# A change to a kernel

A Trainium2 kernel in raw Bass. Each change is traced through the code before it is run; then its result is given, and at the end why.

## The inputs

From the reference program:

~~~python
D_MODEL = 1024
BATCH = 1
SEQ = 512
DEPTH = 2
CHUNK = 64
EPS = 1e-6
NEG_INF = -1e30
ATTN_HEADS = 8
ATTN_KV_HEADS = 2
ATTN_GROUP = ATTN_HEADS // ATTN_KV_HEADS
ATTN_HEAD_DIM = 64
ATTN_WIDTH = ATTN_HEADS * ATTN_HEAD_DIM
ATTN_KV_WIDTH = ATTN_KV_HEADS * ATTN_HEAD_DIM
WINDOW = 128
WINDOW_CHUNKS = WINDOW // CHUNK
BAND = WINDOW_CHUNKS * CHUNK
NUM_BUCKETS = 32
MAX_DISTANCE = 128
POOL_WIDTH = D_MODEL // 2
POOL_WINDOWS = (2, 4, 8, 16)
POOL_GROUPS = len(POOL_WINDOWS)
POOL_GROUP_DIM = POOL_WIDTH // POOL_GROUPS
SSM_WIDTH = D_MODEL
SSM_HEAD_DIM = 64
SSM_HEADS = SSM_WIDTH // SSM_HEAD_DIM
SSM_GROUPS = 4
SSM_HEADS_PER_GROUP = SSM_HEADS // SSM_GROUPS
SSM_STATE = 128
SSM_CONV = 4
SSM_CHUNK = CHUNK
SSM_CONV_DIM = SSM_WIDTH + 2 * SSM_GROUPS * SSM_STATE
N_BRANCHES = 3
IN_WIDTH = sum(IN_SPLITS)
kernel_name = "hybrid_gated_streaming_block"
_drawn_inputs = setup_inputs
def setup_inputs(seed: int = 0) -> dict:
    key = jax.random.key(seed)
    ks = jax.random.split(key, 24)
    f32 = jnp.float32
    def nrm(k, shape, sc):
        return jax.random.normal(k, shape, f32) * sc
    dt0 = jnp.exp(jax.random.uniform(ks[12], (DEPTH, SSM_HEADS), f32, float(np.log(1e-3)), float(np.log(1e-1))))
    return {
        'x': nrm(ks[0], (BATCH, SEQ, D_MODEL), 1.0),
        'c': nrm(ks[1], (BATCH, D_MODEL), 1.0),
        'w_ada': nrm(ks[2], (DEPTH, D_MODEL, 3 * D_MODEL), 0.5 * D_MODEL ** -0.5),
        'b_ada': nrm(ks[3], (DEPTH, 3 * D_MODEL), 0.02),
        'norm_w': 1.0 + nrm(ks[4], (DEPTH, D_MODEL), 0.02),
        'w_in': nrm(ks[5], (DEPTH, D_MODEL, IN_WIDTH), D_MODEL ** -0.5),
        'rel_bias': nrm(ks[6], (NUM_BUCKETS, ATTN_HEADS), 0.5),
        'attn_sinks': nrm(ks[7], (DEPTH, ATTN_HEADS), 1.0),
        'pool_w': nrm(ks[8], (DEPTH, POOL_GROUPS, POOL_GROUP_DIM, POOL_GROUP_DIM), POOL_GROUP_DIM ** -0.5),
        'pool_scale': 1.0 + nrm(ks[9], (DEPTH, POOL_WIDTH), 0.1),
        'conv_w': nrm(ks[10], (DEPTH, SSM_CONV, SSM_CONV_DIM), SSM_CONV ** -0.5),
        'conv_b': nrm(ks[11], (DEPTH, SSM_CONV_DIM), 0.02),
        'dt_bias': dt0 + jnp.log(-jnp.expm1(-dt0)),
        'a_log': jnp.log(jax.random.uniform(ks[13], (DEPTH, SSM_HEADS), f32, 1.0, 16.0)),
        'd_skip': 1.0 + nrm(ks[14], (DEPTH, SSM_HEADS), 0.1),
        'ssm_norm_w': 1.0 + nrm(ks[15], (DEPTH, SSM_WIDTH), 0.02),
        'w_pa': nrm(ks[16], (DEPTH, ATTN_WIDTH, D_MODEL), ATTN_WIDTH ** -0.5),
        'w_pb': nrm(ks[17], (DEPTH, POOL_WIDTH, D_MODEL), POOL_WIDTH ** -0.5),
        'w_pc': nrm(ks[18], (DEPTH, SSM_WIDTH, D_MODEL), SSM_WIDTH ** -0.5),
        'w_out': nrm(ks[19], (DEPTH, D_MODEL, D_MODEL), D_MODEL ** -0.5),
        'final_norm_w': 1.0 + nrm(ks[20], (D_MODEL,), 0.02),
    }
def setup_inputs(seed=0):
    import zlib
    import numpy as np
    out = dict(_drawn_inputs(seed))
    spreads = {}
    factors = {'norm_w': 6.944,
     'rel_bias': 4.758,
     'attn_sinks': 8.0,
     'pool_scale': 4.02,
     'conv_b': 64.0,
     'd_skip': 200.0,
     'ssm_norm_w': 192.149,
     'final_norm_w': 27.304,
     'a_log': 2.864}
    for name, (base, spread) in spreads.items():
        noise = np.random.default_rng([zlib.crc32(name.encode()), seed]).standard_normal(out[name].shape)
        drawn = base * np.exp(spread * noise) if base else spread * noise
        out[name] = __import__('jax').numpy.asarray(drawn.astype(out[name].dtype))
    for name, factor in factors.items():
        out[name] = (out[name] * factor).astype(out[name].dtype)
    return out
~~~

## The kernel

This version passes the check below. Parts that the changes do not touch are left out, as marked.

~~~python
from contextlib import ExitStack
import numpy as np
import concourse.bass as bass
from concourse import mybir
F32 = mybir.dt.float32
F32R = mybir.dt.float32r
ALU = mybir.AluOpType
ACT = mybir.ActivationFunctionType
AX_X = mybir.AxisListType.X
ds = bass.ds
P = 128
SEQ, D, DEPTH = 512, 1024, 2
CHUNK = 64
PAIR = 2 * CHUNK
PAIRS = SEQ // PAIR
KT = D // P
EPS = 1e-6
HEADS, KV, HD = 8, 2, 64
# ... lines 19 to 23 left out
BT_ = PW // P
SH, SG, SP_, SN = 16, 4, 64, 128
HPG = SH // SG
CONV = 4
CONV_DIM = D + 2 * SG * SN
CT = CONV_DIM // P
# ... lines 30 to 32 left out
COL_GL = COL_DT + SH
U_QKV, U_GA, U_Z, U_XBC, U_MIX, U_B, U_C, U_OUT, COUPLES = 0, 3, 5, 9, 17, 29, 37, 45, 49
MIX = 3
V_BADA, V_NORM, V_PSC, V_CB, V_CW, V_SNW = 0, 24, 32, 36, 52, 116
# ... lines 37 to 43 stand in the diff
    rel = np.arange(-(2 * CHUNK - 1), CHUNK)
    half = BUCKETS // 2
    n = np.abs(rel)
    exact = half // 2
# ... lines 48 to 61 left out
def build(nc, x, c, w_ada, b_ada, norm_w, w_in, rel_bias, attn_sinks, pool_w, pool_scale, conv_w, conv_b, dt_bias,
# ... lines 63 to 71 left out
    out_t = out.rearrange("b (t p) n -> (b p) t n", p=P)
    with ExitStack() as ctx:
        def sb(name, shape, dt=F32):
            return ctx.enter_context(nc.sbuf_tensor(name, shape, dt))
        def sem(name):
            return ctx.enter_context(nc.semaphore(name))
        def sem2(name):
            return [sem(f"{name}{b}") for b in range(2)]
        xT = sb("xT", [P, KT, SEQ])
        h_hi = sb("h_hi", [P, KT, SEQ], F32R)
        h_lo = sb("h_lo", [P, KT, SEQ], F32R)
# ... lines 83 to 85 left out
        w_hi = sb("w_hi", [P, 2, KT, P], F32R)
        w_lo = sb("w_lo", [P, 2, KT, P], F32R)
# ... lines 88 to 96 left out
        cols = sb("cols", [P, DEPTH, V_ROWS])
        gmul = sb("gmul", [P, KT])
        fcol = sb("fcol", [P, 2 * KT])
# ... lines 100 to 106 left out
        sm = sb("sm", [P, 5, HEADS])
# ... lines 108 to 117 left out
        step_rows = nc.dram_tensor("step_rows", [PAIRS, SH, PAIR], F32).ap()
        exp_rows = nc.dram_tensor("exp_rows", [PAIRS, SH, PAIR], F32).ap()
# ... lines 120 to 128 left out
        sum_sq = buf_b
        g_log, g_inv, g_tmp = buf_r[:, 0:512], buf_x[:, 0:512], buf_x[:, 512:1024]
        main = [ctx.enter_context(nc.psum_tensor(f"main{b}", [P, SEQ], F32)) for b in range(2)]
# ... lines 132 to 137 stand in the diff
        s_hi = sem2("w_hi_done")
        s_tile, s_evac = sem2("tile_product"), sem2("tile_evacuated")
        s_first, s_head = sem("first_rows_of_out_tile"), sem("first_rows_of_first_couple")
# ... lines 141 to 147 left out
        s_xsq = sem("x_squared")
        s_rT, s_cols, s_cact = sem("rows_transposed"), sem("cols_done"), sem("silu_c_done")
        s_xT, s_xc = sem("x_transposed"), sem("x_copied")
        s_ada = [sem(f"ada_loaded{b}") for b in range(8)]
        s_adau = sem("ada_used")
        s_prod, s_padd, s_xca = sem("ada_scaled"), sem("ada_added"), sem("x_copied_by_act")
        s_adam, s_mod = sem("ada_summed"), sem("mod_done")
# ... lines 155 to 159 left out
        rms = tuple(sem(f"rms_{n}") for n in ("mean", "root", "done", "spread"))
# ... lines 161 to 183 left out
        s_fn, s_fT, s_out = sem("final_scaled"), sem("final_transposed"), sem("out_written")
        s_fc = [sem(f"final_copied{t}") for t in range(PAIRS)]
# ... lines 186 to 195 left out
        q_mean, q_root, q_inv, q_tmp = sm[:, 2, 0:4], sm[:, 2, 4:8], sm[:, 3, 0:4], sm[:, 3, 4:8]
        def heads_of(buf, h, n):
            return buf.rearrange("p (h n) -> p h n", h=h, n=n)
        stage_x = xbc[:, 0:8, :].rearrange("p a b -> p (a b)").rearrange("p (t n) -> p t n", n=D)
# ... lines 200 to 206 left out
        quarter_slab = [t.rearrange("p (k n) -> p k n", n=2 * D // QUARTERS) for t in
                        (zs[:, :, :].rearrange("p a b -> p (a b)"), big[:, 0:4 * D])]
        quarter_acc = [buf_d[:, 0:512], buf_d[:, 512:1024]]
        scaled = [buf_b, buf_x[:, 0:512], buf_x[:, 512:1024]]
# ... lines 211 to 216 left out
        def is_wide(l, u):
            return l == 0 and u in (1, 2)
# ... lines 219 to 229 left out
        def wait_raw(eng, l, u, b, half):
            if l == 0 and u < U_GA:
                eng.wait_ge(s_rawx[u][half], 16)
            else:
                eng.wait_ge(s_raw[b], (l * COUPLES + u - 2) * 16)
# ... lines 235 to 237 left out
        @block.sync
        def _(sp):
            sp.dma_start(stage_e[0:KT, :], c.rearrange("b (a p) -> (b a) p", p=P)).then_inc(s_crow, 16)
# ... lines 241 to 252 stand in the diff
                                     cols_[:, :, w, q * n:(q + 1) * n]).then_inc(s_ada[q % 2 * 4 + g], 16)
            def ada_slab(half, k, n):
                cols_ = w_ada_t[1, k, :, 0:2 * D].rearrange("p (w n) -> p w n", n=D)
                sp.dma_start(half_slab[n % 4].rearrange("p (w n) -> p w n", n=SEQ),
                             cols_[:, :, half * SEQ:(half + 1) * SEQ]).then_inc(s_ada[n % 4], 16)
            def load(l, u, b, w, col, kt=KT):
                if (l, u) == (0, U_GA):
                    for e in range(2):
                        sp.wait_ge(s_split[e], part_count(0, 0, 1, e))
                else:
                    sp.wait_ge(s_split[b], (l * COUPLES + u) * 2)
                sp.dma_start(raw[:, b, 0:kt, :], w[l, :, 0:kt, col:col + P]).then_inc(s_raw[b], 16)
            def wide(half):
                cut = slice(half * BT_, (half + 1) * BT_)
                for u in range(U_GA):
                    sp.dma_start(couple_raw[u][:, cut, :], w_in_t[0, :, cut, u * 2 * P:(u + 1) * 2 * P]
                                 ).then_inc(s_rawx[u][half], 16)
            for t in range(PAIRS):
                sp.dma_start(stage_x[:, t, :], x_t[:, t, :]).then_inc(s_xrow[t], 16)
# ... lines 272 to 279 stand in the diff
                    sp.dma_start(hpar[:, i, :], src.rearrange("l h -> h l")).then_inc(s_small, 16)
            sp.dma_start(sm[:, 0:DEPTH, :], attn_sinks.unsqueeze(0).broadcast_to([P, DEPTH, HEADS])
                         ).then_inc(s_small, 16)
# ... lines 283 to 285 left out
            def section(l, first, n, w, col, after_two=None):
# ... lines 287 to 295 left out
            for l in range(DEPTH):
# ... lines 297 to 310 left out
                for par, half, e in np.ndindex(2, 2, 2):
# ... lines 312 to 314 left out
                    dst = heads_of(buf_s[par * CHUNK:(par + 1) * CHUNK, :], HEADS, P)
# ... lines 316 to 330 left out
                def decay_rows(p):
                    for half in range(2):
                        first = step_rows.offset + (p * SH + half * SH // 2) * PAIR
                        sp.dma_start(decay[half], bass.AP(tensor=step_rows.tensor, offset=first,
                                                          ap=[[0, P], [1, SH // 2 * PAIR]])).then_inc(s_srow[half], 16)
                for p in range(0, PAIRS):
# ... lines 337 to 346 left out
                    if p < PAIRS - 1:
# ... lines 348 to 352 left out
                        for e in range(2):
                            first = exp_rows.offset + ((p + 1) * SH + e) * PAIR
# ... lines 355 to 357 left out
                def next_slab(l, half, k):
                    n = half * KT + k
                    if l + 1 < DEPTH:
                        sp.wait_ge(s_yz, (l + 1) * PAIRS)
                        if n >= 4:
                            sp.wait_ge(s_adau, ADA0 + n - 3)
# ... lines 364 to 367 left out
                    next_slab(l, 0, m)
                for m in range(0, KT):
                    load(l, m + U_C, 0, w_in_t, m * P + (COL_GL + 2 * D))
# ... lines 371 to 380 stand in the diff
            def alone(ins):
                ins.then_inc(s_c0, 1)
                filled[0] += 1
# ... lines 384 to 390 left out
            for h in range(SH // 2):
                cut = seg0[:, h * P:(h + 1) * P]
# ... lines 393 to 395 left out
            def split_half(l, u, b, half, kt=KT):
                raw_b, hi_b, lo_b = w_bufs(l, u, b)
                cut = slice(half * BT_, (half + 1) * BT_)
                pool.wait_ge(s_hi[b], part_count(l, u, half, b) if kt == KT else (l * COUPLES + u) * 2 + 2)
                nc.gpsimd.tensor_tensor(lo_b[:, cut, :], raw_b[:, cut, :], hi_b[:, cut, :].bitcast(F32), ALU.subtract
                                        ).then_inc(s_split[b], 2 * BT_ // kt)
            def split(l, u, b, kt=KT):
                for half in range(kt // BT_):
                    split_half(l, u, b, half, kt)
            def section(l, first, n, kt1=KT):
                for j in range(0, n):
# ... lines 407 to 428 stand in the diff
                for u in range(U_GA if l == 0 else 0, U_GA + 1):
                    split(l, u, 0)
                    split(l, u, 1)
                pool.wait_ge(s_tile[0], l * COUPLES + 2)
# ... lines 433 to 439 left out
                for p in range(0, PAIRS):
# ... lines 441 to 448 left out
                    nc.gpsimd.tensor_tensor(sq[:, :, 0], sq[:, :, 0], sq[:, :, 1], ALU.add).then_inc(s_ysum, 1)
                section(l, U_B, KT, BT_)
                section(l, U_C, COUPLES - U_C)
        @block.tensor
        def _(pe):
            def mm(o, a, b_, start=True, stop=True):
# ... lines 455 to 461 stand in the diff
                    if ready is not None:
                        pe.wait_ge(ready, l * KT + k + 1)
                    mm(main[b][:, :], hi_b[:, k, :], rhs_hi[:, k0 + k, :], k == 0, False)
                    mm(main[b][:, :], hi_b[:, k, :], rhs_lo[:, k0 + k, :], False, False)
                    last = mm(main[b][:, :], lo_b[:, k, :], rhs_hi[:, k0 + k, :], False, k == kt - 1)
                last.then_inc(s_tile[b], 1)
            def out_part(l, b, k0, k1):
                u, ps = U_OUT, (main[0][:, :], psB[:, 0:512])[b]
                if (k0, b) == (0, 0):
                    pe.wait_ge(s_evac[b], l * COUPLES + u)
# ... lines 472 to 481 left out
            def h_tile(l, u, b, ready=None):
                tile(l, u, b, h_hi, h_lo, ready=ready)
            def to_rows(k):
                pe.wait_ge(s_fn, k + 1)
                for t, ps in enumerate((psA, psB, psC)):
                    last = nc.tensor.transpose(ps[:, k * P:(k + 1) * P], zs[:, k, t * P:(t + 1) * P], ident[:, :])
                if k == KT - 1:
                    last.then_inc(s_fT, 1)
            def sum_squares(l, ps):
# ... lines 491 to 498 stand in the diff
                last.then_inc(s_stat, 1)
            def spread(ps, sems, n):
                pe.wait_ge(sems[2], n)
                for t in range(4):
                    last = mm(ps[:, t * P:(t + 1) * P], q_inv[:, t:t + 1].broadcast_to([P, P]), ident[:, :])
                last.then_inc(sems[3], 1)
            pe.wait_ge(s_ident, 1)
            pe.wait_ge(s_crow, 16)
            nc.tensor.transpose(main[0][:, 0:KT], stage_e[0:KT, :], ident[0:KT, 0:KT]).then_inc(s_cT, 1)
            pe.wait_ge(s_const, 1)
            def x_rows(t):
                ps = psA if t % 2 == 0 else psB
                pe.wait_ge(s_xrow[t], 16)
                if t >= 2:
                    pe.wait_ge(s_xc, t - 1)
                for k in range(KT):
                    last = nc.tensor.transpose(ps[:, k * P:(k + 1) * P], stage_x[:, t, k * P:(k + 1) * P],
# ... lines 516 to 532 stand in the diff
                for i in range(KT):
                    for e in range(2):
                        last = mm(psC1[e * 64:(e + 1) * 64, 256 + 2 * i:258 + 2 * i],
                                  ident[0:SH, 2 * i + e:2 * i + e + 1].broadcast_to([SH, 64]), hpar[:, 2, :])
                last.then_inc(s_ds, 1)
            def wide_part(i, k0, k1):
                u, b = WIDE[i]
                _, hi_b, lo_b = w_bufs(0, u, b)
                for k in range(k0, k1):
# ... lines 542 to 544 left out
                    mm(wide_ps[i], hi_b[:, k, :], h_lo[:, k, :], False, False)
                    last = mm(wide_ps[i], lo_b[:, k, :], h_hi[:, k, :], False, k == KT - 1)
                if k1 == KT:
# ... lines 548 to 550 left out
            pe.wait_ge(s_rows, 16 * N_ROWS)
            for l in range(DEPTH):
                nc.tensor.transpose(main[0][:, l * P:l * P + V_ROWS], stage_v[0:V_ROWS, l, :],
# ... lines 554 to 569 stand in the diff
                    i, e, kv = h // 2, h % 2, h // GROUP
                    c0 = (e * BT_ + i) * P
                    rows = slice(e * HD, (e + 1) * HD)
# ... lines 573 to 577 left out
                    mm(psA[0:64, c0:c0 + 64], q0, k_t[:, own:own + CHUNK])
# ... lines 579 to 635 left out
            def pool_mm(l, p):
                pe.wait_ge(s_pool, l * PAIRS + p + 1)
                pe.wait_ge(s_stu, l * (PAIRS - 1) + min(p + 1, PAIRS - 1))
                mm(psC0, poolw[:, p, :], pooled).then_inc(s_pm, 1)
# ... lines 640 to 645 left out
            for l in range(DEPTH):
                if l == 0:
                    h_tile(l, 2, 1)
                else:
                    for b in range(2):
                        pe.wait_ge(s_split[b], l * COUPLES * 2 + 2)
                        pe.wait_ge(s_evac[b], l * COUPLES)
# ... lines 653 to 665 stand in the diff
                    h_tile(l, u, 0)
                    h_tile(l, u, 1)
                pe.wait_ge(s_dts, l + 1)
                for k in range(KT):
                    mm(psC0[0:3 * SH, :], dt_w[:, k, :], h_hi[:, k, :], k == 0, False)
                    last = mm(psC0[0:3 * SH, :], dt_w[:, k, :], h_lo[:, k, :], False, k == KT - 1)
                last.then_inc(s_dtp, 1)
# ... lines 673 to 680 stand in the diff
                pe.wait_ge(s_gsu[1], (l + 1) * (KT // 2))
                for j in range(KT):
                    last = mm(psB[:, j:j + 1], gate_acc[:, j * P:(j + 1) * P], ones[:, 0:1])
                last.then_inc(s_gsm, 1)
                pe.wait_ge(s_dg, l + 1)
                for t in range(PAIRS):
                    nc.tensor.transpose(psC0[:, t * SH:(t + 1) * SH], buf_d[0:SH, t * P:(t + 1) * P],
                                        ident[0:SH, 0:SH])
                mm(psC0[:, P:P + PAIRS * SH], ones[0:SH, 0:1].broadcast_to([SH, P]), buf_w[0:SH, 0:PAIRS * SH]).then_inc(s_dtT, 1)
# ... lines 690 to 730 left out
                for k0, k1 in ((0, KT - 2), (KT - 2, KT)):
                    for b in range(2):
                        out_part(l, b, k0, k1)
                for u in range(U_OUT + 1, COUPLES):
                    for b in range(2):
                        h_tile(l, u, b)
                        if l == DEPTH - 1:
# ... lines 738 to 750 stand in the diff
                last = nc.tensor.transpose(main[k // BT_][:, k % BT_ * P:(k % BT_ + 1) * P],
                                           zs[:, k, t * P:(t + 1) * P], ident[:, :])
            last.then_inc(s_fT, 1)
        @block.scalar
        def _(act):
            def f(o, i, func, **kw):
                return nc.scalar.activation(o, i, func, **kw)
            def w_hi_half(l, u, b, half, kt=KT, free=None):
                raw_b, hi_b, _ = w_bufs(l, u, b)
                if free is not None:
                    act.wait_ge(*free)
                elif not is_wide(l, u):
                    act.wait_ge(s_tile[b], 1 if (l, u) == (0, 3) else l * COUPLES + u)
                wait_raw(act, l, u, b, half)
                k = half * BT_
                f(hi_b[:, k:k + BT_, :], raw_b[:, k:k + BT_, :], ACT.Copy).then_inc(s_hi[b], 2 * BT_ // kt)
# ... lines 767 to 769 left out
            def squares(j, base, l=None, updated=None):
                for b in range(2):
# ... lines 772 to 778 left out
                    act.wait_ge(s_evac[b], updated)
                    act.wait_ge(s_sum, base // KT * (KT - 1) + j * 2)
                    f(misc[:, b, :], at(xT, j * 2 + b), ACT.Square, scale=D ** -0.5).then_inc(s_sq, 1)
            def seed(sems, n):
                act.wait_ge(sems[0], n)
                f(q_root, q_mean, ACT.Sqrt).then_inc(sems[1], 1)
            act.wait_ge(s_cT, 1)
            f(fcol[:, 0:KT], main[0][:, 0:KT], ACT.Silu).then_inc(s_cact, 1)
            for first, src in ((V_BADA, b_ada), (V_NORM, norm_w), (V_PSC, pool_scale), (V_CB, conv_b),
                               (V_SNW, ssm_norm_w)):
                n = src.shape[1] // P
                act.dma_start(stage_v[first:first + n, :, :], src.rearrange("l (a p) -> a l p", p=P)
# ... lines 791 to 795 left out
            def x_square(t):
                act.wait_ge(s_xrow[t], 16)
                f(x_sq[t], stage_x[:, t, :], ACT.Square, scale=D ** -0.5, accum_out=sm[:, 4, t:t + 1]).then_inc(s_xsq, 1)
# ... lines 799 to 838 stand in the diff
            act.wait_ge(s_small, 16 * N_SMALL)
            f(hpar[:, 3, :], hpar[:, 1, :], ACT.Exp).then_inc(s_ea0, 1)
            for i, (u, b) in enumerate(WIDE):
                act.wait_ge(s_tile[b], u + 1)
                f(qkv[:, i], wide_ps[i], ACT.Copy).then_inc(s_evac[b], 1)
                if i < 2:
                    w_hi_part(0, U_GA, b)
            act.wait_ge(s_tile[1], U_GA)
            f(qkv[:, 5], main[1][:, :], ACT.Copy).then_inc(s_evac[1], 1)
            for l in range(DEPTH):
                lcol = cols[:, l]
                if l > 0:
                    w_hi_part(l, 0, 1)
                    for k in range(KT):
                        h_high(l, k)
                        if k == KT - 2:
                            for b in range(2):
                                w_hi_half(l, 1, b, 0, free=(s_head, l))
                def evac(u, b, dst, func, kt=KT):
# ... lines 858 to 864 stand in the diff
                            evac(u, b, qkv[:, 2 * u + b], ACT.Copy)
                act.wait_ge(s_evac[0], l * COUPLES + 3)
                for e in range(2):
# ... lines 868 to 876 left out
                f(buf_w[0:SH, 0:512], buf_d[0:SH, 512:1024], ACT.Exp, scale=-1.0).then_inc(s_dte, 1)
# ... lines 878 to 883 left out
                def evac_z(j, b):
                    act.wait_ge(s_tile[b], l * COUPLES + j + (U_Z + 1))
                    f(at(zs, j * 2 + b), main[b][:, :], ACT.Silu).then_inc(s_evac[b], 1)
# ... lines 887 to 893 left out
                for p in range(0, PAIRS):
                    def first_tap(i):
# ... lines 896 to 899 left out
                        act.wait_ge(s_tile[b], l * COUPLES + p * 2 + (U_XBC + i // 2 + 1))
                        f(cvb[:, b, :], main[b][:, :], ACT.Identity, bias=lcol[:, ds(p * 4 + (V_CB + i), 1)],
                          scale=lcol[:, ds(p * 4 + (V_CW + (CONV - 1) * CT + i), 1)]).then_inc(s_cv, 1)
                    def conv_silu(i):
                        b = i % 2
                        act.wait_ge(s_evac[b], l * COUPLES + p * 2 + (U_XBC + i // 2 + 1))
# ... lines 906 to 912 left out
                    f(sm[:, 3, :], sm[:, 3, :], ACT.Exp).then_inc(s_ex, 1)
# ... lines 914 to 918 left out
                    f(buf_w, psB[:, :], ACT.Copy).then_inc(s_pTc, 1)
# ... lines 920 to 922 left out
                for p in range(0, PAIRS):
                    u = p * MIX + U_MIX
                    def sigmoid(m):
                        w_hi_part(l, u + (2 + m), 0)
                        act.wait_ge(s_tile[0], l * COUPLES + u + (2 + m))
                        act.wait_ge(s_evac[1], l * COUPLES + u + (1 + m))
                        f(gate, main[0][:, :], ACT.Sigmoid).then_inc(s_evac[0], 1)
                    w_hi_part(l, u, 1)
                    act.wait_ge(s_tile[0], l * COUPLES + u + 1)
                    f(u_sb[p], main[0][:, :], ACT.Copy).then_inc(s_evac[0], 1)
# ... lines 933 to 936 left out
                    if p < PAIRS - 1:
                        act.wait_ge(s_btr, l * (PAIRS - 1) + p + 1)
                        act.wait_ge(s_yb, l * PAIRS + p)
                        f(buf_b, psC1, ACT.Copy).then_inc(s_btk, 1)
# ... lines 941 to 944 left out
                    f(buf_x.rearrange("p (i n) -> p i n", n=PAIR), xbc[:, 0:KT, ds(p * PAIR, PAIR)], ACT.Square,
                      scale=(D // SG) ** -0.5).then_inc(s_ysq, 1)
                    act.wait_ge(s_yb32, l * PAIRS + p + 1)
                    f(at(y_hi, p + BT_), buf_b, ACT.Copy).then_inc(s_ybh, 1)
                    sigmoid(1)
                    act.wait_ge(s_yn, l * PAIRS + p + 1)
                    f(g_log, psC1, ACT.Ln, bias=eps[:, 0:1]).then_inc(s_glog, 1)
                    act.wait_ge(s_glog, l * PAIRS + p + 1)
                    f(g_inv, g_log, ACT.Exp, scale=-0.5).then_inc(s_gseed, 1)
                def gate_tile(u):
                    act.wait_ge(s_tile[0], l * COUPLES + u + 1)
                    act.wait_ge(s_evac[1], l * COUPLES + u)
                    f(gate, main[0][:, :], ACT.Sigmoid).then_inc(s_evac[0], 1)
                def yc_hi(k):
                    f(at(y_hi, k), at(xbc, k), ACT.Copy, scale=lcol[:, ds(k + V_SNW, 1)]).then_inc(s_ych, 1)
# ... lines 960 to 981 left out
                def merged_hi(k):
                    act.wait_ge(s_acc, l * 2 * KT + k + (KT + 1))
                    f(at(h_hi, k), at(merged, k), ACT.Copy).then_inc(s_mh, 1)
# ... lines 985 to 987 left out
                w_hi_half(l, U_OUT + 1, 0, 0, free=(s_first, l + 1))
                merged_hi(KT - 1)
                for j in range(0, KT // 2 - 1):
                    squares(j, l * KT, l, l * COUPLES + j + (U_OUT + 1))
                squares(KT // 2 - 1, l * KT, None, (l + 1) * COUPLES)
# ... lines 993 to 1000 stand in the diff
            tt, ts_, stt = nc.vector.tensor_tensor, nc.vector.tensor_scalar, nc.vector.scalar_tensor_tensor
            def add_squares(j, b, base):
# ... lines 1003 to 1037 stand in the diff
                    ts_(ada_acc[half], half_slab[n % 4], fcol[:, k:k + 1], None, ALU.mult).then_inc(s_adau, 1)
                else:
                    dve.wait_ge(s_adau, ADA0 + n)
                    stt(ada_acc[half], half_slab[n % 4], fcol[:, k:k + 1], ada_acc[half], ALU.mult, ALU.add
                        ).then_inc(s_adau, 1)
            def modulation(l, sums, k0, k1):
                n = k1 - k0
                m_ = mod[:, l].rearrange("p (w k) -> p w k", w=2)[:, :, k0:k1]
# ... lines 1046 to 1049 left out
            def half_mod(l, half):
                dve.wait_ge(s_adam, QUARTERS + half + 1)
                modulation(l, psB[:, half * SEQ:half * SEQ + KT], half * BT_, (half + 1) * BT_)
            def quarter_mod(q):
                dve.wait_ge(s_adam, q + 1)
                modulation(0, quarter_ps[q][:, q * QUARTERS:(q + 1) * QUARTERS], 2 * q, 2 * q + 2)
            def h_32(l, k):
                if k >= 4:
                    dve.wait_ge(s_h, l * KT + k - 3)
                stt(h_tmp[k % 4], xT[:, k], mod[:, l, KT + k:KT + k + 1], psC0, ALU.mult, ALU.mult).then_inc(s_h32, 1)
            def h_low(l, k):
                dve.wait_ge(s_hhi, l * KT + k + 1)
                stt(h_lo[:, k], h_tmp[k % 4], mod[:, l, k:k + 1], h_hi[:, k].bitcast(F32), ALU.add, ALU.subtract
                    ).then_inc(s_h, 1)
            def x_copy(t):
                ps = psA if t % 2 == 0 else psB
                dve.wait_ge(s_xT, t + 1)
                nc.vector.tensor_copy(xT[:, :, t * P:(t + 1) * P], ps[:, :].rearrange("p (k n) -> p k n", n=P)
                                      ).then_inc(s_xc, 1)
# ... lines 1069 to 1076 stand in the diff
                if q == 0:
                    dve.wait_ge(rms[3], 1)
                    dve.wait_ge(s_xc, 2)
                    dve.wait_ge(s_xca, 2)
                h_32(0, 2 * q)
# ... lines 1082 to 1087 stand in the diff
            for l in range(DEPTH):
                nc.vector.tensor_copy(sink[:, l, :].rearrange("p (e i) -> p e i", e=2),
                                      sm[:, l, :].rearrange("p (i e) -> p e i", e=2))
            dve.wait_ge(s_ea0, 1)
            ch.link(ts_(hpar[:, 3, :], hpar[:, 3, :], -1.0, None, ALU.mult))
            for l in range(DEPTH):
                lcol, gskip = cols[:, l], dskip[:, l]
                if l > 0:
                    dve.wait_ge(rms[3], l + 1)
# ... lines 1097 to 1108 left out
                tt(v, v, psC0[2 * SH:3 * SH, :], ALU.add).then_inc(s_dtx, 1)
                dve.wait_ge(s_dte, l + 1)
                ts_(u_, e_, 1.0, None, ALU.add).then_inc(s_dtu, 1)
# ... lines 1112 to 1120 left out
                for c_ in range(PAIRS):
                    cut = slice(c_ * PAIR, (c_ + 1) * PAIR)
# ... lines 1123 to 1150 left out
                for b in range(2):
                    dve.wait_ge(s_evac[b], l * COUPLES + U_Z)
                def conv_taps(p, i):
                    b = i % 2
                    dve.wait_ge(s_cv, l * CT + p * 4 + (i + 1))
                    for tap in range(CONV - 2, -1, -1):
# ... lines 1157 to 1162 left out
                        else:
                            ins.then_inc(s_evac[b], 1)
                def attention(p):
# ... lines 1166 to 1174 left out
                    tt(sm[:, 3, :], at(sink, l), sm[:, 0, :], ALU.subtract).then_inc(s_nm, 1)
# ... lines 1176 to 1200 left out
                def seg_sums(p):
                    for half in range(2):
                        dve.wait_ge(s_srow[half], (l * PAIRS + p + 1) * 16)
                        nc.vector.tensor_tensor_scan(out=decay[half], data0=decay[half], data1=seg0[:, :],
                                                     initial=NEG_INF, op0=ALU.add, op1=ALU.max).then_inc(s_diff, 1)
                def mix(p):
# ... lines 1207 to 1209 left out
                    def merge_a(m):
                        dve.wait_ge(s_pool, l * PAIRS + p + 1)
                        dve.wait_ge(s_tile[1], l * COUPLES + u + (2 + m))
                        dve.wait_ge(s_evac[0], l * COUPLES + u + (2 + m))
                        tt(at(merged, p * 2 + m), main[1][:, :], gate, ALU.mult).then_inc(s_evac[1], 1)
# ... lines 1215 to 1237 left out
                    dve.wait_ge(s_evac[0], l * COUPLES + u + 1)
# ... lines 1239 to 1246 left out
                    tt(pooled[:, 0:16], few, u_sb[p][:, 0:16], ALU.subtract).then_inc(s_pool, 1)
# ... lines 1248 to 1251 left out
                    if p < PAIRS - 1:
                        dve.wait_ge(s_st, l * (PAIRS - 1) + p + 1)
                        if p == 0:
                            nc.vector.tensor_copy(buf_s, psC[:, :]).then_inc(s_stu, 1)
                        else:
                            ch.link(tt(s_h, s_h, decb[:, p].unsqueeze(2).broadcast_to(per_head), ALU.mult))
                            tt(buf_s, buf_s, psC[:, :], ALU.add).then_inc(s_stu, 1)
# ... lines 1259 to 1270 left out
                    tt(xbc[:, 0:KT, tok], xbc[:, 0:KT, tok], zs[:, :, tok], ALU.mult).then_inc(s_yz, 1)
                    dve.wait_ge(s_pm, l * PAIRS + p + 1)
                    dve.wait_ge(s_evac[1], l * COUPLES + u + 1)
                    stt(buf_b, psC0, lcol[:, col_at(p + V_PSC)], pgate, ALU.mult, ALU.mult).then_inc(s_yb32, 1)
                    dve.wait_ge(s_ybh, l * PAIRS + p + 1)
                    tt(at(y_lo, p + BT_), buf_b, at(y_hi, p + BT_).bitcast(F32), ALU.subtract).then_inc(s_yb, 1)
# ... lines 1277 to 1281 left out
                    stt(g_tmp, psC1, EPS, g_tmp, ALU.add, ALU.mult).then_inc(s_gread, 1)
# ... lines 1283 to 1290 left out
                def merge(branch, m):
# ... lines 1292 to 1294 left out
                    dve.wait_ge(s_tile[1], l * COUPLES + u + 1)
                    dve.wait_ge(s_evac[0], l * COUPLES + u + 1)
                    tt(buf_r[:, 0:512], main[1][:, :], gate, ALU.mult).then_inc(s_evac[1], 1)
                    dve.wait_ge(s_evac[1], l * COUPLES + u + 1)
                    tt(at(merged, m), at(merged, m), buf_r[:, 0:512], ALU.add).then_inc(s_acc, 1)
# ... lines 1300 to 1303 left out
                def merged_lo(k):
                    dve.wait_ge(s_mh, l * KT + k + 1)
                    tt(at(h_lo, k), at(merged, k), at(h_hi, k).bitcast(F32), ALU.subtract).then_inc(s_m, 1)
# ... lines 1307 to 1327 left out
                for j in range(0, KT // 2):
                    for b in range(2):
                        dve.wait_ge(s_tile[b], l * COUPLES + j + (U_OUT + 1))
                        k = j * 2 + b
                        stt(at(xT, k), psB[:, 0:512] if k == 1 else main[b][:, :], gmul[:, k:k + 1], at(xT, k), ALU.mult, ALU.add
                            ).then_inc(s_evac[b], 1)
                        if l == DEPTH - 1:
                            dve.wait_ge(s_evac[b], l * COUPLES + j + (U_OUT + 1))
                            ts_(zs[:, k, :], xT[:, k], fcol[:, KT + k:KT + k + 1], None, ALU.mult).then_inc(s_fn, 1)
# ... lines 1337 to 1342 left out
            dve.wait_ge(rms[2], DEPTH + 1)
            dve.wait_ge(s_fT, 1)
            ts_(stage_x[:, 1, :], psB[:, :], q_inv[:, 1:2], None, ALU.mult).then_inc(s_fc[1], 1)
# ... lines 1346 to 1348 left out
            last.then_inc(s_fc[3], 1)
# ... lines 1350 to 1368 left out
~~~

## The check

Each version is built for the chip and then run in the instruction-level simulator with its race detector on. The run must end, and the outputs must be finite and agree with the reference within bounds. A version can fail by a data race, a semaphore race, a deadlock, NaN or inf, wrong values, a read of memory that it has not written, or a refusal by the build. The simulator fills memory that was never written with NaN and refuses most reads of bytes that still belong to an earlier tile.

## Change 1, to the kernel above

~~~diff
--- before.py
+++ after.py
@@ -37,7 +37,9 @@
 V_ROWS = 124
 WIDE = [(0, 0), (0, 1), (1, 0), (1, 1), (2, 0)]
 QUARTERS = 4
-ADA0 = KT + 3 * 5
+OWN = 4
+ADAQ = KT - OWN + 1
+ADA0 = QUARTERS * ADAQ
 BANDW = 192
 DTW = KT * 3 * SH
 def rel_buckets():
@@ -132,6 +134,7 @@
         psA = ctx.enter_context(nc.psum_tensor("psA", [P, 1024], F32))
         psB = ctx.enter_context(nc.psum_tensor("psB", [P, 1024], F32))
         psC = ctx.enter_context(nc.psum_tensor("psC", [P, 1024], F32))
+        psA_halves = psA[:, 0:512], psA[:, 512:1024]
         psC0, psC1 = psC[:, 0:512], psC[:, 512:1024]
         s_raw, s_split = sem2("raw_loaded"), sem2("w_split")
         s_rawx = [[sem(f"raw_wide_loaded{u}{half}") for half in range(2)] for u in range(3)]
@@ -241,12 +244,11 @@
             def quarter(q):
                 n = D // QUARTERS
                 for g in range(KT // 2):
-                    if q == 2:
-                        sp.wait_ge(s_adau, 2 * g + 2)
-                    if q == 3 and g < 2:
-                        sp.wait_ge(s_prod, 2 * g + 2)
-                    if q == 3 and g >= 2:
-                        sp.wait_ge(s_adau, KT + (2 if g == 2 else 5))
+                    if q >= 2:
+                        if 2 * g < OWN:
+                            sp.wait_ge(s_prod, (q - 2) * OWN + 2 * g + 2)
+                        else:
+                            sp.wait_ge(s_adau, (q - 2) * ADAQ + (2, ADAQ)[g - 2])
                     cols_ = w_ada_t[0, 2 * g:2 * g + 2, :, 0:2 * D].rearrange("k p (w n) -> p k w n", n=D)
                     for w in range(2):
                         sp.dma_start(quarter_slab[q % 2][:, 2 * g:2 * g + 2, w * n:(w + 1) * n],
@@ -272,8 +274,8 @@
             quarter(0)
             wide(0)
             quarter(1)
+            quarter(2)
             wide(1)
-            quarter(2)
             quarter(3)
             with nc.allow_non_contiguous_dma("three tables of 32 values"):
                 for i, src in enumerate((dt_bias, a_log, d_skip)):
@@ -371,10 +373,14 @@
                     load(l, m + U_C, 1, w_pc_t, m * P)
                     next_slab(l, 1, m)
                 section(l, U_OUT, KT, w_out_t, 0)
-            for t in range(PAIRS):
+            for half in range(2):
+                cut = slice(half * 512, (half + 1) * 512)
+                sp.wait_ge(s_fc[0], half + 1)
+                sp.dma_start(out_t[:, 0, cut], stage_x[:, 0, cut]).then_inc(s_out, 16)
+            for t in range(1, PAIRS):
                 sp.wait_ge(s_fc[t], 1)
                 sp.dma_start(out_t[:, t, :], stage_x[:, t, :]).then_inc(s_out, 16)
-            sp.wait_ge(s_out, 16 * PAIRS)
+            sp.wait_ge(s_out, 16 * (PAIRS + 1))
         @block.gpsimd
         def _(pool):
             filled = [0]
@@ -407,22 +413,19 @@
                     split(l, first + j, 0)
                     split(l, first + j, 1, kt1)
             def add_products(q):
-                for k in range(1, BT_):
-                    pool.wait_ge(s_prod, (q - 1) * BT_ + k + 1)
+                for k in range(1, OWN):
+                    pool.wait_ge(s_prod, q * OWN + k + 1)
                     if k > 1:
-                        pool.wait_ge(s_padd, (q - 1) * (BT_ - 1) + k - 1)
+                        pool.wait_ge(s_padd, q * (OWN - 1) + k - 1)
                     nc.gpsimd.tensor_tensor(scaled[0], scaled[0], scaled[2 - k % 2], ALU.add).then_inc(s_padd, 1)
             for l in range(DEPTH):
                 if l == 0:
-                    for u, b in WIDE[:3]:
+                    add_products(0)
+                    for u, b in WIDE:
                         split_half(l, u, b, 0)
                     add_products(1)
-                    for u, b in WIDE[3:]:
-                        split_half(l, u, b, 0)
-                    for u, b in WIDE[:2]:
-                        split_half(l, u, b, 1)
                     add_products(2)
-                    for u, b in WIDE[2:]:
+                    for u, b in WIDE:
                         split_half(l, u, b, 1)
                     add_products(3)
                     split(l, 2, 1)
@@ -455,7 +458,7 @@
                 return nc.tensor.matmul(o, a, b_, start=start, stop=stop)
             def tile(l, u, b, rhs_hi, rhs_lo, k0=0, kt=KT, ready=None):
                 _, hi_b, lo_b = w_bufs(l, u, b)
-                pe.wait_ge(s_evac[b], 1 if is_wide(l, u) else l * COUPLES + u)
+                pe.wait_ge(s_evac[b], 1 if is_wide(l, u) else l * COUPLES + (0 if u == 1 else u))
                 for k in range(kt):
                     if k % BT_ == 0:
                         pe.wait_ge(s_split[b], (l * COUPLES + u) * 2 + (k + BT_) * 2 // kt)
@@ -491,8 +494,6 @@
                 pe.wait_ge(s_sum, (l + 1) * (KT - 1))
                 for t in range(PAIRS):
                     mm(ps[:, t:t + 1], sum_sq[:, t * P:(t + 1) * P], ones[:, 0:1], t == 0, False)
-                if l == DEPTH - 1:
-                    to_rows(KT - 1)
                 pe.wait_ge(s_sq, (l + 1) * KT)
                 for t in range(PAIRS):
                     last = mm(ps[:, t:t + 1], misc[:, 1, t * P:(t + 1) * P], ones[:, 0:1], False, t == PAIRS - 1)
@@ -516,17 +517,18 @@
                                                ident[:, :])
                 last.then_inc(s_xT, 1)
             def quarter_sums(q):
-                pe.wait_ge(s_adau, KT + 5 * q)
+                pe.wait_ge(s_adau, (q + 1) * ADAQ)
                 for j in range(QUARTERS):
                     last = mm(quarter_ps[q][:, q * QUARTERS + j:q * QUARTERS + j + 1], quarter_acc[q % 2][:, j * P:(j + 1) * P],
                               ones[:, 0:1])
                 last.then_inc(s_adam, 1)
-            def half_sums(half):
+            def half_sums(half, j0=0, j1=KT):
                 pe.wait_ge(s_adau, ADA0 + (half + 1) * KT)
-                for j in range(KT):
+                for j in range(j0, j1):
                     last = mm(psB[:, half * SEQ + j:half * SEQ + j + 1], ada_acc[half][:, j * P:(j + 1) * P],
                               ones[:, 0:1])
-                last.then_inc(s_adam, 1)
+                if j1 == KT:
+                    last.then_inc(s_adam, 1)
             def small_tables():
                 pe.wait_ge(s_small, 16 * N_SMALL)
                 mm(psC1[0:HEADS, 0:BANDW], stage_rel, stage_hot)
@@ -554,16 +556,18 @@
                                     ident[0:V_ROWS, 0:V_ROWS])
             nc.tensor.transpose(main[0][:, 2 * P:2 * P + 2 * KT], stage_e[0:2 * KT, :],
                                 ident[0:2 * KT, 0:2 * KT]).then_inc(s_rT, 1)
-            spread(psC0, rms, 1)
             quarter_sums(0)
             pe.wait_ge(s_cols, 2)
+            spread(psC0, rms, 1)
+            pe.wait_ge(s_xc, 2)
             pe.wait_ge(s_xca, 2)
             for q in range(QUARTERS):
                 for i in range(5):
+                    if q < QUARTERS - 1 and i == 4:
+                        quarter_sums(q + 1)
                     wide_part(i, 2 * q, 2 * q + 2)
-                    if (q, i) in ((0, 2), (1, 3), (2, 3)):
-                        quarter_sums(q + 1)
-            small_tables()
+                if q == 2:
+                    small_tables()
             def scores(l, p):
                 pe.wait_ge(s_nm, l * PAIRS + p)
                 for h in range(HEADS):
@@ -653,13 +657,15 @@
                     for k in range(KT):
                         pe.wait_ge(s_hhi, l * KT + k + 1)
                         for b in range(2):
-                            mm(main[b][:, :], w_hi[:, b, k, :], h_hi[:, k, :], k == 0, False)
-                            mm(main[b][:, :], w_lo[:, b, k, :], h_hi[:, k, :], False, False)
+                            mm(psA_halves[b], w_hi[:, b, k, :], h_hi[:, k, :], k == 0, False)
+                            mm(psA_halves[b], w_lo[:, b, k, :], h_hi[:, k, :], False, False)
                         pe.wait_ge(s_h, l * KT + k + 1)
                         for b in range(2):
-                            last = mm(main[b][:, :], w_hi[:, b, k, :], h_lo[:, k, :], False, k == KT - 1)
+                            last = mm(psA_halves[b], w_hi[:, b, k, :], h_lo[:, k, :], False, k == KT - 1)
                             if k == KT - 1:
                                 last.then_inc(s_tile[b], 1)
+                        if k == 0:
+                            half_sums(1)
                         if k == BT_ - 1:
                             last.then_inc(s_head, 1)
                 for u in range(U_GA if l == 0 else 1, U_GA + 1):
@@ -673,8 +679,7 @@
                 for u in range(U_GA + 1, U_XBC):
                     h_tile(l, u, 0)
                     h_tile(l, u, 1)
-                for b in range(2):
-                    pe.wait_ge(s_evac[b], l * COUPLES + U_XBC)
+                pe.wait_ge(s_evac[1], l * COUPLES + U_GA)
                 for t in range(PAIRS):
                     last = nc.tensor.transpose(psC1[:, t * P:(t + 1) * P], qkv[:, 5, t * P:(t + 1) * P], ident[:, :])
                 last.then_inc(s_vT, 1)
@@ -738,13 +743,14 @@
                             pe.wait_ge(s_evac[1], l * COUPLES + U_OUT + 1)
                             to_rows(2 * (u - U_OUT) + b - 2)
                 if l + 1 < DEPTH:
+                    half_sums(0, 0, BT_)
                     sum_squares(l, psC0)
-                    half_sums(0)
+                    half_sums(0, BT_, KT)
                     spread(psC0, rms, l + 2)
-                    half_sums(1)
             to_rows(KT - 2)
             pe.wait_ge(s_evac[0], DEPTH * COUPLES)
             sum_squares(DEPTH - 1, main[0])
+            to_rows(KT - 1)
             pe.wait_ge(rms[0], DEPTH + 1)
             t = PAIRS - 1
             for k in range(KT):
@@ -799,40 +805,44 @@
             f(sm[:, 4, 4:5], eps[:, 0:1], ACT.Sqrt)
             for t in range(PAIRS):
                 x_square(t)
-            seed(rms, 1)
-            for t in range(2, PAIRS):
-                act.wait_ge(s_xT, t + 1)
-                f(xT[:, :, t * P:(t + 1) * P], (psA, psB)[t % 2][:, :].rearrange("p (k n) -> p k n", n=P), ACT.Copy
-                  ).then_inc(s_xca, 1)
-            act.wait_ge(s_rT, 1)
-            f(cols[:, :, :], main[0][:, 0:2 * P].rearrange("p (l n) -> p l n", l=DEPTH)[:, :, 0:V_ROWS], ACT.Copy
-              ).then_inc(s_cols, 1)
-            f(fcol[:, KT:2 * KT], main[0][:, 2 * P + KT:2 * P + 2 * KT], ACT.Copy).then_inc(s_cols, 1)
+            def x_out():
+                for t in range(2, PAIRS):
+                    act.wait_ge(s_xT, t + 1)
+                    f(xT[:, :, t * P:(t + 1) * P], (psA, psB)[t % 2][:, :].rearrange("p (k n) -> p k n", n=P), ACT.Copy
+                      ).then_inc(s_xca, 1)
+                act.wait_ge(s_rT, 1)
+                f(cols[:, :, :], main[0][:, 0:2 * P].rearrange("p (l n) -> p l n", l=DEPTH)[:, :, 0:V_ROWS], ACT.Copy
+                  ).then_inc(s_cols, 1)
+                f(fcol[:, KT:2 * KT], main[0][:, 2 * P + KT:2 * P + 2 * KT], ACT.Copy).then_inc(s_cols, 1)
+                seed(rms, 1)
             def h_high(l, k):
                 act.wait_ge(s_h32, l * KT + k + 1)
                 f(h_hi[:, k], h_tmp[k % 4], ACT.Identity, bias=mod[:, l, k:k + 1]).then_inc(s_hhi, 1)
             def products(q):
-                for k in range(BT_):
+                for k in range(OWN):
                     act.wait_ge(s_ada[q % 2 * 4 + k // 2], (q // 2 + 1) * 32)
-                    if k == 0 and q > 1:
-                        act.wait_ge(s_adau, KT + (q - 2) * 5 + 4)
-                    if k == BT_ - 1:
-                        act.wait_ge(s_padd, (q - 1) * (BT_ - 1) + 1)
-                    f(scaled[2 - k % 2] if k else scaled[0], quarter_slab[q % 2][:, k], ACT.Copy,
-                      scale=fcol[:, k:k + 1]).then_inc(s_prod, 1)
-            for u, b in WIDE:
+                    if q > 0 and k == 0:
+                        act.wait_ge(s_adau, q * ADAQ - 1)
+                    if k == OWN - 1:
+                        act.wait_ge(s_padd, q * (OWN - 1) + 1)
+                    f(scaled[2 - k % 2] if k else scaled[0], quarter_slab[q % 2][:, k], ACT.Copy, scale=fcol[:, k:k + 1]).then_inc(s_prod, 1)
+            act.wait_ge(s_cact, 1)
+            products(0)
+            x_out()
+            for u, b in WIDE[:4]:
                 w_hi_half(0, u, b, 0)
-            products(1)
             h_high(0, 0)
             h_high(0, 1)
+            w_hi_half(0, 2, 0, 0)
+            products(1)
+            h_high(0, 2)
+            h_high(0, 3)
+            products(2)
             for u, b in WIDE:
                 w_hi_half(0, u, b, 1)
-            products(2)
-            h_high(0, 2)
-            h_high(0, 3)
-            products(3)
             h_high(0, 4)
             h_high(0, 5)
+            products(3)
             w_hi_part(0, 2, 1)
             h_high(0, 6)
             h_high(0, 7)
@@ -858,7 +868,7 @@
                     for half in range(1 if u == 0 else 0, kt // BT_):
                         w_hi_half(l, u + 1, b, half, kt)
                     act.wait_ge(s_tile[b], l * COUPLES + u + 1)
-                    f(dst, main[b][:, :], func).then_inc(s_evac[b], 1)
+                    f(dst, psA_halves[b] if u == 0 else main[b][:, :], func).then_inc(s_evac[b], 1)
                 if l > 0:
                     for u in range(U_GA):
                         for b in range(2):
@@ -993,8 +1003,10 @@
                 seed(rms, l + 2)
             act.wait_ge(rms[2], DEPTH + 1)
             act.wait_ge(s_fT, 1)
-            for t, ps in ((0, psA), (2, psC)):
-                f(stage_x[:, t, :], ps[:, :], ACT.Copy, scale=q_inv[:, t:t + 1]).then_inc(s_fc[t], 1)
+            for half in range(2):
+                cut = slice(half * 512, (half + 1) * 512)
+                f(stage_x[:, 0, cut], psA[:, cut], ACT.Copy, scale=q_inv[:, 0:1]).then_inc(s_fc[0], 1)
+            f(stage_x[:, 2, :], psC[:, :], ACT.Copy, scale=q_inv[:, 2:3]).then_inc(s_fc[2], 1)
         @block.vector
         def _(dve):
             ch = Chain(dve, s_dve)
@@ -1003,35 +1015,36 @@
                 dve.wait_ge(s_sq, base + j * 2 + (b + 1))
                 tt(sum_sq, sum_sq, misc[:, b, :], ALU.add).then_inc(s_sum, 1)
                 dve.wait_ge(s_sum, base // KT * (KT - 1) + j * 2 + (b + 1))
-            def inverse_root(sems, summed, count, n, ps, q_tmp=q_tmp):
+            def mean_square(sems, summed, count, ps):
                 dve.wait_ge(summed, count)
                 ts_(q_mean, ps[:, 0:4], EPS, None, ALU.add).then_inc(sems[0], 1)
+            def root_of(sems, n, q_tmp=q_tmp):
                 dve.wait_ge(sems[1], n)
                 ch.link(nc.vector.reciprocal(q_inv, q_root))
                 ch.link(stt(q_tmp, q_inv, -0.5, q_inv, ALU.mult, ALU.mult))
                 ch.link(tt(q_tmp, q_tmp, q_mean, ALU.mult))
                 stt(q_inv, q_tmp, 1.5, q_inv, ALU.add, ALU.mult).then_inc(sems[2], 1)
-            def use_quarter(q):
-                done = KT + (q - 1) * 5 if q else 0
-                first = BT_ if q else 0
-                for k in range(first, KT):
+            def inverse_root(sems, summed, count, n, ps, q_tmp=q_tmp):
+                mean_square(sems, summed, count, ps)
+                root_of(sems, n, q_tmp)
+            def use_rows(q, k0, k1):
+                for k in range(k0, k1):
                     dve.wait_ge(s_ada[q % 2 * 4 + k // 2], (q // 2 + 1) * 32)
                     part = quarter_slab[q % 2][:, k]
+                    done = q * ADAQ + k - OWN
+                    if k == KT - 1:
+                        dve.wait_ge(s_padd, (q + 1) * (OWN - 1))
+                        dve.wait_ge(s_adau, done)
+                        tt(psC1, psC1, scaled[0], ALU.add).then_inc(s_adau, 1)
+                    if k == KT - 1:
+                        done += 1
                     if done:
                         dve.wait_ge(s_adau, done)
-                    if q and k == KT - 1:
-                        dve.wait_ge(s_padd, q * (BT_ - 1))
-                        tt(psC1, psC1, scaled[0], ALU.add).then_inc(s_adau, 1)
-                        done += 1
-                        dve.wait_ge(s_adau, done)
-                    if k == first:
+                    if k == OWN:
                         ts_(psC1, part, fcol[:, k:k + 1], None, ALU.mult).then_inc(s_adau, 1)
                     else:
                         stt(psC1 if k < KT - 1 else quarter_acc[q % 2], part, fcol[:, k:k + 1], psC1, ALU.mult, ALU.add
                             ).then_inc(s_adau, 1)
-                    done += 1
-                    if (q, k) == (0, 1):
-                        inverse_root(rms, s_xsq, PAIRS, 1, sm[:, 4])
             def use_slab(half, k, n):
                 dve.wait_ge(s_ada[n % 4], 64 + (n // 4 + 1) * 16)
                 if k == 0:
@@ -1069,8 +1082,11 @@
             dve.wait_ge(s_cact, 1)
             x_copy(0)
             x_copy(1)
+            use_rows(0, OWN, OWN + 1)
+            mean_square(rms, s_xsq, PAIRS, sm[:, 4])
+            use_rows(0, OWN + 1, KT)
+            root_of(rms, 1)
             for q in range(QUARTERS):
-                use_quarter(q)
                 if q == 0:
                     dve.wait_ge(s_cols, 2)
                 quarter_mod(q)
@@ -1082,6 +1098,8 @@
                 h_32(0, 2 * q + 1)
                 h_low(0, 2 * q)
                 h_low(0, 2 * q + 1)
+                if q < QUARTERS - 1:
+                    use_rows(q + 1, OWN, KT)
             dve.wait_ge(s_ds, 1)
             nc.vector.tensor_copy(stage_band, psC1[0:HEADS, 0:BANDW]).then_inc(s_bndc, 1)
             nc.vector.tensor_copy(dskip[:, :, :], psC1[:, 256:256 + 2 * KT].rearrange("p (i l) -> p l i", l=DEPTH))
~~~

### Trace

1. Hunks in order.
- Constants: `OWN = 4`, `ADAQ = 5`, `ADA0 = 20` (was 23).
- `psA_halves` names the two banks of psA.
- `quarter(q)`: new waits on `s_prod` and `s_adau` before slab reuse. `quarter(2)` goes ahead of `wide(1)`.
- The output of t=0 is sent in two DMAs; `s_out` is awaited at 80.
- Pool: `add_products(0..3)` among the half splits.
- PE: `tile` waits `l * COUPLES` for u=1; `to_rows(KT-1)` moves; `quarter_sums` counts change; `half_sums` gains a range.
- PE: the spread follows `quarter_sums(0)` and the columns; `small_tables` moves to q=2.
- PE, layer 1 head: psA instead of main, with `half_sums(1)` at k=0.
- PE: the wait before the v transposes becomes `s_evac[1]` at `l*COUPLES+U_GA`.
- ACT: `products(0)`, `x_out`, new order of halves; `evac` reads psA for u=0; two copies for t=0.
- DVE: `mean_square`/`root_of` are split, `use_rows` replaces `use_quarter`, and the q loop is reordered.

2. Count of `s_adau`. In `use_rows(q,4,8)`, k=4 waits 5q and gives 5q+1, k=5 gives +2, k=6 gives +3. At k=7 it waits 5q+3, the `tt` gives 5q+4, it waits for that, and the `stt` gives 5q+5. Four quarters end at 20 = ADA0. `quarter_sums(q)` waits (q+1)*5, which is exact. The slabs of layer 1 then continue from 20 with `ADA0 + n`, so no old constant remains in a printed line.

3. Can `scaled` be overwritten early? ACT writes scaled[0], [1], [2], [1]. Its k=3 waits `s_padd` 3q+1, the Pool add that read scaled[1]. Its k=0 for q=1 waits `s_adau` 4, the `tt` that reads scaled[0]; for q=3 it waits 14 = 10+4. That `tt` followed `s_padd` 3(q+1), so Pool's last read of scaled[1] is finished too. `fcol` is ready through `act.wait_ge(s_cact, 1)`.

4. Can SP overwrite a slab in use? For q=2, g=0 and 1 wait `s_prod` 2 and 4, covering rows 0-3 read by ACT. g=2 and 3 wait `s_adau` 2 and 5, covering rows 4-7 read by DVE. For q=3 the waits are 6, 8, 7 and 10. Each slab semaphore reaches 32 per visit and is refilled only after its own reader has passed, so no increments mix.

5. Startup cycle? DVE: x_copy(0), x_copy(1), row 4, mean, rows 5-7 (needs padd 3), then the root. ACT: squares, products(0), where k=3 needs padd 1 from Pool's first job, then `x_out`, which waits `s_xT` 4 and `s_rT`, then the seed. Of DVE and ACT, PE needs only `s_xc` 1 and 2 for x rows 2 and 3. So the seed is reached, and PE passes `s_cols` 2 and `rms[2]` and spreads.
- q=0: DVE h_32(0), h_32(1), then h_low, which needs ACT's h_high(0), h_high(1) after four half conversions. ACT then converts (2,0) half 0 before products(1). Pool needs that conversion before `add_products(1)`, and it comes first.
- Middle: PE reaches `quarter_sums(2)` at q=1, i=4 and waits 15. DVE gives it after h_low(3); ACT gave h_high(3) and then products(2). Pool has add_products(2) directly after add_products(1). It holds.
- Last: ACT converts all second halves of `WIDE` before h_high(4), h_high(5) and products(3). Pool splits those halves before add_products(3). SP has `wide(1)` after `quarter(2)`, whose waits (prod 2, 4; adau 2, 5) are long met. `quarter_sums(3)` waits 20, which DVE gives after h_low(5).
No cycle in printed lines. Per parity b the order of conversions and splits is unchanged, so `part_count` still fits.

6. Is psC1 free when `small_tables` runs? PE has just passed `s_adau` 20, whose last instruction is DVE's last read of psC1. `s_small` comes from loads SP issues after `quarter(3)`, none printed waiting on PE's q=3. DVE's copies wait `s_ds`. If `quarter_ps[3]` lay in psC1, the DVE read of it would collide; its definition is left out. For other placements the wide groups are in different banks, so their has_written bits stay.

7. Spread later: psC0 is written after `rms[2]`, and `h_32` waits `rms[3]`. The wide products now start after both `s_xc` 2 and `s_xca` 2, so x staging in psA and psB has been read. `quarter_sums(q+1)` needs adau counts DVE gives only after `quarter_mod(q)`, so a shared sums bank is not written during its read.

8. products(0) now precedes `s_rT`. Could `scaled` overlay `stage_v`, `stage_e` or `x_sq`? Their definitions are left out, so this stays open. The ACT squares precede on the same strict FIFO queue.

9. Layer 1 head. PE fills psA_halves with `s_tile[b]` 50, and ACT evacuates `psA_halves[b] if u == 0`. `tile(1,1)` writes main[b] after evac[b] 49, layer 0's last DVE read. `tile(1,2)` waits 51, covering both ACT reads. Later scores in psA are thereby after the evacuation. Layer 0's psA readers stand before the squares and evacuations that PE has awaited.

10. `half_sums(0,0,4)` writes psB bank 0. PE passed evac[1] 46 in an earlier h_tile, so DVE's read of k=1 is over. Every column is a complete start/stop matmul, so clearing bits between them loses nothing. Both halves signal once, at `j1 == KT`. `half_sums(1)` now follows `s_h` 9 (k=0). DVE would deadlock if it ran `half_mod(1)` before `h_low(1,0)`; that order is left out. Since `h_32(1,4)` needs `s_h` 9 first and half 1 serves k≥4 only, a placement after h_low(0) is possible but not shown.

11. v transposes. Data: qkv[:,5] is covered by evac[1] 49l+3. WAR on psC1 in layer 0: DVE read the small tables before its dt work. Tile 8 waited evac 8, an ACT z evacuation placed after the dt exponentials. ACT's wait on DVE there is in left-out lines, though `s_dtx` and `s_dte` bracket it. The remaining z evacuation touches main, not psC1.

12. End. `sum_squares` in main[0] no longer encloses the transposes of psA-psC, and `to_rows(KT-1)` still gives `s_fT` 1 before the readers. `s_fc[0]` reaches 1 then 2, SP waits `half + 1`, and five DMAs give 80. The [P,512] cuts match on both sides. `root_of` reads q_mean after the ACT root, itself after `rms[0]`.

13. Weighing. No printed line gives a fault; counts, slots and queue orders agree. Open points are the left-out placement of `half_mod(1)`, the aliases of `scaled`, and `quarter_ps[3]`. The riskiest new access is `small_tables` writing psC1 amid the wide phase, closed by `pe.wait_ge(s_adau, (q + 1) * ADAQ)` at 20. A pass is forecast; next would come a race through a hidden alias, or a deadlock at `half_sums(1)`.

Verdict before the run: it passes the check (chance of passing: 77 in 100).

### Result

The version passed the check. It also gave the right result on a Trainium2 chip.

## Why change 1 passed

A near version failed with a data race:

~~~text
RaceCondition: Single-core race (core 0)
READ(fcol) without proper synchronization with prior op WRITE(fcol) which is Activation instruction #1, but this READ is only synchronized with Activation instructions through #0.
Prior Instruction I-7565 : ACT Activation wait:S[c_transposed]>=1 out=[dt.float32@fcol_set:[[16, 128], [1, 8]]] in=[dt.float32@main0_set:[[512, 128], [1, 8]], 0, 1, 0] func=ActivationFunctionType.Silu  update:S[silu_c_done]++1
[cut]
~~~

From that version to this one (the hunks that bear on the fault; 9 others are left out):

~~~diff
--- before.py
+++ after.py
@@ -824,10 +822,10 @@
                 for k in range(OWN):
                     act.wait_ge(s_ada[q % 2 * 4 + k // 2], (q // 2 + 1) * 32)
-                    if q > 0:
-                        if k == 0:
-                            act.wait_ge(s_adau, (q - 1) * ADAQ + 4)
-                        else:
-                            act.wait_ge(s_padd, (q - 1) * (OWN - 1) + k)
-                    f(scaled[k], quarter_slab[q % 2][:, k], ACT.Copy, scale=fcol[:, k:k + 1]).then_inc(s_prod, 1)
+                    if q > 0 and k == 0:
+                        act.wait_ge(s_adau, q * ADAQ - 1)
+                    if k == OWN - 1:
+                        act.wait_ge(s_padd, q * (OWN - 1) + 1)
+                    f(scaled[2 - k % 2] if k else scaled[0], quarter_slab[q % 2][:, k], ACT.Copy, scale=fcol[:, k:k + 1]).then_inc(s_prod, 1)
+            act.wait_ge(s_cact, 1)
             products(0)
             x_out()
~~~

The easiest place to break is the new early `products(0)`. Its `scale=fcol[:, k:k + 1]` reads the column that ACT has just written with `f(fcol[:, 0:KT], ..., ACT.Silu).then_inc(s_cact, 1)`. The line `act.wait_ge(s_cact, 1)` before `products(0)` keeps it right.

The near version lacks that wait, and its message names the write: the Silu Activation I-7565, output `fcol`, with `silu_c_done` incremented. It says the READ is synchronised only through Activation #0, while the Silu is #1. The reading instruction is cut off; it is likely the first copy of `products(0)`.

The rule comes from the message: between two Activation instructions, order on the engine does not cover a read after a write. The Vector engine page of the Trainium skill supports it for the chip: a ScalarE accumulator output used as the next op's `scale` was read stale on trn2 without a semaphore. Whether this `fcol` read goes stale on a chip is not run.

In the kernel before the change, `seed(rms, 1)` stood ahead of `products(1)`. It waits on a DVE increment issued after `dve.wait_ge(s_cact, 1)`. The change moves the seed behind `products(0)`, so that cover is lost.

The changed counts also agree: 5 increments per quarter, 20 in all.

The trace in hindsight. Step 3 decided it, if briefly: `fcol` "is ready through `act.wait_ge(s_cact, 1)`". It did not say that same-engine order would be too weak or that the moved seed had given the cover, and step 13 ranked `small_tables` as riskiest instead.



Steps 6, 8, 10 and 11 rested partly on left-out lines: the place of `quarter_ps[3]`, the aliases of `scaled`, the place of `half_mod(1)`, and ACT's waits around the dt work. The pass settles these for the checker: no race through a hidden alias, and no deadlock at `half_sums(1)`. The right result on a chip is one run's evidence. Step 8's remark on the FIFO queue gives issue order only.

To carry over. When an ACT instruction that takes a per-partition `scale` is moved earlier, find who wrote that operand. If ACT itself did, look for a wait on the writer's own semaphore, and check whether the moved code has passed an indirect wait that used to cover it.
